# A change to a kernel

A Trainium2 kernel in Tile for eight cores. Each change is traced through the code before it is run; then its result is given, and at the end why.

## The inputs

From the reference program:

~~~python
D_MODEL = 1024
BATCH = 1
SEQ = 512
DEPTH = 2
DEC_BATCH = 1
DEC_SEQ = 512
PAST_LEN = 128
GRID_W = 64
QBLK = 128
N_MEM = 256
EPS = 1e-6
ROPE_THETA = 10000.0
A_HEADS = 8
A_KV_HEADS = 2
A_GROUP = A_HEADS // A_KV_HEADS
A_DIM = 64
B_HEADS = 4
B_DIM = 64
B_VDIM = 2 * B_DIM
A_Q = A_HEADS * A_DIM
A_KV = A_KV_HEADS * A_DIM
B_QK = B_HEADS * 2 * B_DIM
B_V = B_HEADS * B_VDIM
EVEN_IN = A_Q + 2 * A_KV + 2 * B_QK + B_V
EVEN_MIX = A_HEADS * A_DIM + B_HEADS * B_VDIM
C_HEADS = 16
C_Q_RANK = 384
C_KV_RANK = 256
C_NOPE = 64
C_ROPE = 32
C_VDIM = 64
ODD_IN = C_Q_RANK + C_KV_RANK + C_ROPE
C_MIX = C_HEADS * C_VDIM
X_HEADS = 4
X_DIM = D_MODEL // X_HEADS
D_FF = ((-(-8 * D_MODEL // 3) + 255) // 256) * 256
N_EVEN = (DEPTH + 1) // 2
N_ODD = DEPTH // 2
kernel_name = 'hybrid_gqa_diff_mla_encoder'
~~~

The reference program's inputs, by name, type and shape, before any split over the cores:

~~~text
x_prompt: bfloat16 [1, 512, 1024]
x_sample: bfloat16 [1, 512, 1024]
mem_prompt: bfloat16 [1, 256, 1024]
mem_sample: bfloat16 [1, 256, 1024]
norm_mix: bfloat16 [2, 1024]
e_w_in: bfloat16 [1, 1024, 2304]
e_q_norm: bfloat16 [1, 64]
e_k_norm: bfloat16 [1, 64]
e_lam_q1: bfloat16 [1, 64]
e_lam_k1: bfloat16 [1, 64]
e_lam_q2: bfloat16 [1, 64]
e_lam_k2: bfloat16 [1, 64]
e_subln: bfloat16 [1, 128]
e_w_out: bfloat16 [1, 1024, 1024]
o_w_in: bfloat16 [1, 1024, 672]
o_q_norm: bfloat16 [1, 384]
o_kv_norm: bfloat16 [1, 256]
o_w_uq: bfloat16 [1, 384, 1536]
o_w_ukv: bfloat16 [1, 256, 2048]
o_w_out: bfloat16 [1, 1024, 1024]
norm_cross: bfloat16 [2, 1024]
norm_mem: bfloat16 [2, 1024]
w_cq: bfloat16 [2, 1024, 1024]
w_ckv: bfloat16 [2, 1024, 2048]
w_co: bfloat16 [2, 1024, 1024]
norm_ffn: bfloat16 [2, 1024]
w_gu: bfloat16 [2, 1024, 5632]
w_down: bfloat16 [2, 2816, 1024]
final_norm: bfloat16 [1024]
~~~

## The kernel

This version passes the check below. Parts that the changes do not touch are left out, as marked.

~~~python
import contextlib
import functools
import math
import numpy as np
from concourse import mybir, bass
from concourse.masks import make_identity
from concourse.libnrt import (
    TRN2_NUM_CORES_PER_NODE as NODE,
    PhysicalAddress,
    get_dma_mask_from_physical,
    logical_to_physical_core_id,
)
BF = mybir.dt.bfloat16
F16 = mybir.dt.float16
F32 = mybir.dt.float32
AL = mybir.AluOpType
AF = mybir.ActivationFunctionType
AX = mybir.AxisListType
EPS = 1e-6
def input_shard_spec():
    return {
        "o_w_uq": (None, None, ("core_b", "hbm")),
        "o_w_ukv": (None, None, ("core_b", "hbm")),
        "w_down": (None, "hbm", None),
    }
@functools.cache
def plan(group, node_id_4, include_self):
# ... lines 28 to 31 left out
    for lg, ps in enumerate(phys_of):
        first = lg - lg % group
        taken, writes = 0, []
        for q, pd in enumerate(phys_of[first:first + group]):
            if pd == ps and not include_self:
                continue
            free = get_dma_mask_from_physical(ps, pd) & ~taken
# ... lines 39 to 45 left out
def exchange(tc, group, src_of, dst_of, out, include_self=True, expected_ns=None):
    exchange_pieces(tc, group, [(src_of, dst_of, out)], include_self, expected_ns)
# ... lines 48 to 112 left out
def rope_tables():
    S, GW = 512, 64
    f = (np.float32(10000.0) ** (-np.arange(16, dtype=np.float32) / np.float32(16))).astype(np.float32)
    r = np.repeat(np.arange(S // GW, dtype=np.float32), GW)
    c = np.tile(np.arange(GW, dtype=np.float32), S // GW)
    ax = np.concatenate([r[:, None] * f, c[:, None] * f], axis=-1).astype(np.float32)
    lin = (np.arange(S, dtype=np.float32)[:, None] * f).astype(np.float32)
    return ax, lin
class InOrder:
    def __init__(self, tc, eng):
        self.tc, self.eng = tc, eng
    def __getattr__(self, name):
        f = getattr(self.eng, name)
        def call(*a, **k):
            return self.tc.keep_in_program_order(f(*a, **k))
        return call
def kernel(tc, ins, outs):
    nc = tc.nc
    V, A, P, T, SY = nc.vector, nc.scalar, nc.gpsimd, InOrder(tc, nc.tensor), nc.sync
    V2, A2 = InOrder(tc, nc.vector), InOrder(tc, nc.scalar)
    pin = tc.keep_in_program_order
    ax, lin = rope_tables()
    csA = nc.inline_tensor(
        np.tile(np.concatenate([np.cos(ax), np.sin(ax)], -1), (2, 1)).astype(np.float32), name="cs_axial"
# ... lines 137 to 142 left out
    cT4 = nc.inline_tensor((np.tile(cT, (4, 2)) * sc_mla).astype(np.float32), name="cos_t4")
    sT4 = nc.inline_tensor((np.tile(sT, (4, 2)) * sc_mla).astype(np.float32), name="sin_t4")
# ... lines 145 to 167 left out
    ):
        stage = contextlib.ExitStack()
        ep = stage.enter_context(tc.sbuf_pool(name="e", bufs=1))
        def zt(shape, dt, name):
            return e0.tile(shape, dt, name=name)
        def pt(shape, dt, name):
            return cp.tile(shape, dt, name=name)
        def ct(shape, dt, name):
            return ep.tile(shape, dt, name=name)
        def rt(shape, dt, name, bufs=2, tag=None):
            return rp.tile(shape, dt, name=name, tag=tag or name, bufs=bufs)
        def et(shape, dt, name, bufs=2):
            return ep.tile(shape, dt, name=name, tag=name, bufs=bufs)
        def w8():
            return wp.tile([128, 4096], BF, name="w8", tag="w8")
        def mm_t(name="mm"):
            return pp.tile([128, 512], F32, name=name, tag="mm", bufs=4)
        def tp_t(shape, dt, tag="tp"):
            return pp.tile(shape, dt, name=tag, tag=tag, bufs=2)
# ... lines 187 to 192 left out
        def x_load(n, c):
            if c == 0:
                A.dma_start(out=gv0[:], in_=ins["norm_mix"][:, :].rearrange("l (a b) -> (l a) b", b=128))
            for t in range(4):
                (SY, A)[t % 2].dma_start(out=xs[:, t, c * 512:(c + 1) * 512],
                                         in_=ins[n][0, bass.ds(((pid + 1 + t) % 4) * 128, 128), c * 512:(c + 1) * 512])
# ... lines 199 to 202 left out
        def load_in(cols):
            for dst, n, off in cols:
                w_, d0 = (wa, dst) if dst < 384 else (wb, dst - 384)
                SY.dma_start(out=w_[:, :, d0:d0 + n], in_=ew[:, :, bass.ds(off, n)])
# ... lines 207 to 237 left out
        def wload(src, n_a, n_c):
            t = w8()
            v = t[:, 0:n_a * n_c].rearrange("p (a c) -> p a c", a=n_a)
            if guard[0]:
                pin(P.memset(t[:, 0:1], 0.0))
                guard[0] = False
            st = 2 if n_a == 8 else 1
            for a in range(0, n_a, st):
                SY.dma_start(out=v[:, a:a + st], in_=src[:, a:a + st])
            return v
        load_in(((0, 128, j * 128), (128, 64, 512 + (j // 2) * 64), (192, 64, 640 + (j // 2) * 64),
                 (256, 128, 1792 + j * 128)))
        def gv_load():
            for r0, n in ((0, "norm_mem"), (16, "norm_cross"), (32, "norm_ffn")):
                SY.dma_start(out=gv[r0:r0 + 16, :], in_=ins[n][:, :].rearrange("l (a b) -> (l a) b", b=128))
# ... lines 253 to 261 left out
        def load_ckv(l):
            src = ins["w_ckv"][l].rearrange("(a p) c -> p a c", p=128)
            v = w8()[:].rearrange("p (a c) -> p a c", a=8) if l else ct([128, 8, 512], BF, "wckv0")
            SY.dma_start(out=v[:, :, 0:256], in_=src[:, :, bass.ds(j * 256, 256)])
            SY.dma_start(out=v[:, :, 256:512], in_=src[:, :, bass.ds(1024 + j * 256, 256)])
            return v
# ... lines 268 to 274 left out
        def diff_stack():
            for m in range(2):
                ms_ = slice(m * 64, (m + 1) * 64)
                for dst, r0, src in ((dqa, 0, qdh), (dqa, 64, qdl), (dqb, 0, qdh), (dka, 0, kdh), (dka, 64, kdh),
                                     (dkb, 0, kdl)):
                    SY.dma_start(out=dst[r0:r0 + 64, m, :], in_=src[ms_, :])
        def load_sq(ap):
            v = ap.rearrange("(a p) c -> p a c", p=128)
            return [wload(v[:, 0:4, :], 4, 1024), wload(v[:, 4:8, :], 4, 1024)]
        def load_ffn(l):
            gu = ins["w_gu"][l].rearrange("(a p) c -> p a c", p=128)
            par = pid % 2
            gus = []
            for c0, n in ((0, 512), (512, 512), (1024, 384)):
                g = wload(gu[:, :, bass.ds(par * 1408 + c0, n)], 8, n)
                u = wload(gu[:, :, bass.ds(2816 + par * 1408 + c0, n)], 8, n)
                gus.append((g, u))
            dn = ins["w_down"][l].rearrange("(a p) c -> p a c", p=128)
            dns = [wload(dn[:, a:a + n, :], n, 1024) for a, n in ((0, 4), (4, 4), (8, 3))]
            return gus, dns
        def bcast(ap, n, name):
            t = ct([128, n], BF, name)
            SY.dma_start(out=t[:], in_=ap.to_broadcast([128, n]))
            return t
        def rstd_of(mean, w, name):
            r = rt([128, w], F32, name)
            t = rt([128, w], F32, name + "_t")
            V.tensor_scalar(t[:], mean, EPS, None, AL.add)
            P.tensor_tensor(out=r[:], in0=t[:], in1=mhalf[:, 0:w], op=AL.pow)
            return r
        gT = pt([128, 64], F32, "gT")
        def gain_T(src, c0, n):
            gps = tp_t([128, n], BF)
            T.transpose(gps[:], src[:], idb[0:n, 0:n])
            V.tensor_copy(gT[:, c0:c0 + n], gps[:])
# ... lines 310 to 319 left out
        def diff_mm(i, d):
            for k, src in enumerate((xh, xl)):
                T.matmul(dps[i][:], wb[:, d, i * 128:(i + 1) * 128], src[:, d, :],
                         start=(d == 0 and k == 0), stop=(d == 7 and k == 1))
        def small_tables():
            smb = ct([128, 512], F32, "smb")
# ... lines 326 to 338 left out
        def x_T(d):
            ps = tp_t([128, 512], BF, "pv" if d % 2 else "tp")
            for t in range(4):
                T.transpose(ps[:, t * 128:(t + 1) * 128], xs[:, t, d * 128:(d + 1) * 128], idb[:])
            pin(A.activation(xh[:, d, :], ps[:], AF.Copy, scale=gT[:, d:d + 1]))
            pin(V.scalar_tensor_tensor(xl[:, d, :], ps[:], gT[:, d:d + 1], xh[:, d, :], AL.mult, AL.subtract))
# ... lines 345 to 348 left out
        for d in range(4, 8):
            x_T(d)
            diff_mm(0, d - 2)
        sq = rt([128, 1024], BF, "sq", 2, tag="scr")
        sq2 = rt([128, 1024], BF, "sq2", 2, tag="scr")
        ss = ct([128, 4], F32, "ss")
        for t in range(4):
            if t % 2 == 0:
                pin(A.activation(sq[:], xs[:, t, :], AF.Square, scale=1.0 / 32.0, accum_out=ss[:, t:t + 1]))
            else:
                pin(V.tensor_tensor_reduce(sq2[:], xs[:, t, :], xs[:, t, :], 1.0 / 1024.0, 0.0, AL.mult, AL.add, ss[:, t:t + 1]))
        rx = rstd_of(ss[:], 4, "rx")
        def diags(r, n, name):
            ds_ = []
            for t in range(n):
                d_ = ct([128, 128], F32, f"{name}{t}")
                V.tensor_scalar(d_[:], idf[:], r[:, t:t + 1], None, AL.mult)
                ds_.append(d_)
            return ds_
# ... lines 368 to 373 left out
        def bc_rows(ds_, name):
            n = len(ds_)
            o = (ct if name == "rxb" else pt)([128, n * 128], F32, name)
            ps = mm_t()
            for t in range(n):
                T.matmul(ps[:, t * 128:(t + 1) * 128], ones[:], ds_[t][:], start=True, stop=True)
            V.tensor_copy(o[:], ps[:, 0:n * 128])
            return o
        ls = ct([128, 2], F32, "ls")
        V.tensor_reduce(ls[:], lp[:], axis=AX.X, op=AL.add)
        le = ct([128, 2], F32, "le")
        A.activation(le[:], ls[:], AF.Exp)
        nlam = zt([128, 1], F32, "nlam")
        V.tensor_tensor(out=nlam[:], in0=le[:, 1:2], in1=le[:, 0:1], op=AL.subtract)
        V.tensor_scalar(nlam[:], nlam[:], -0.2, None, AL.add)
        qgT = [arena[:, (4 + i) * 512:(5 + i) * 512] for i in range(2)]
        kg1 = arena[:, 6 * 512:7 * 512]
# ... lines 391 to 402 left out
        def mem_T(d):
            ps = tp_t([128, 256], BF, "pv" if d % 2 else "tp")
            for t in range(2):
                T.transpose(ps[:, t * 128:(t + 1) * 128], mem[:, t, d * 128:(d + 1) * 128], idb[:])
            A.activation(mh0[:, d, :], ps[:], AF.Copy, scale=gT[:, 16 + d:17 + d])
            V.scalar_tensor_tensor(ml0[:, d, :], ps[:], gT[:, 16 + d:17 + d], mh0[:, d, :], AL.mult, AL.subtract)
            A.activation(mh1[:, d, :], ps[:], AF.Copy, scale=gT[:, 24 + d:25 + d])
        def mem_stats():
            ssm = ct([128, 2], F32, "ssm")
            A.activation(sq[:], mem[:, 0, :], AF.Square, scale=1.0 / 32.0, accum_out=ssm[:, 0:1])
            V.tensor_tensor_reduce(sq2[:], mem[:, 1, :], mem[:, 1, :], 1.0 / 1024.0, 0.0, AL.mult, AL.add, ssm[:, 1:2])
            rm = rstd_of(ssm[:], 2, "rm")
            rmd = diags(rm, 2, "rmd")
            return rm, rmd
        def diff_out():
            rxb = bc_rows(rxd, "rxb")
            for ps, hi, lo, s in ((dps[0], qdh, qdl, 0.125), (dps[1], kdh, kdl, 1.0)):
                f = et([128, 512], F32, "dqk", 1)
                V.scalar_tensor_tensor(f[:], ps[:], s, rxb[:], AL.mult, AL.mult)
                A.copy(hi[:], f[:])
                V.tensor_tensor(out=lo[:], in0=f[:], in1=hi[:], op=AL.subtract)
        for t in range(4):
# ... lines 425 to 433 left out
            for d in range(8):
                for k, src in enumerate((xh, xl)):
                    T.matmul(ps[:, 0:384], src[:, d, t * 128:(t + 1) * 128], wa[:, d, :],
                             start=(d == 0 and k == 0), stop=(d == 7 and k == 1))
            if t == 0:
                gain_T(gv, 16, 48)
                mem_T(0)
                mem_T(1)
            qk = et([128, 384], F32, "qk")
            A.activation(qk[:], ps[:, 0:384], AF.Copy, scale=rx[:, t:t + 1])
            A.copy(vgh[:, t, 0:64], qk[:, 192:256])
            A.copy(vdh[:, t, :], qk[:, 256:384])
            q3 = qk[:, 0:192].rearrange("p (h c) -> p h c", h=3)
            s3 = et([128, 3, 64], F32, "s3")
            A.activation(s3[:], q3, AF.Square, scale=0.125)
            sh = et([128, 3], F32, "sh")
            V.tensor_reduce(sh[:], s3[:], axis=AX.X, op=AL.add)
            rh = rstd_of(sh[:], 3, "rh")
            for h in range(3):
                V.scalar_tensor_tensor(s3[:, h, :], q3[:, h, :], rh[:, h:h + 1], gqk[h][:, 0:64], AL.mult, AL.mult)
            x0 = s3[:].rearrange("p h (i two) -> p h i two", two=2)[:, :, :, 0]
            x1 = s3[:].rearrange("p h (i two) -> p h i two", two=2)[:, :, :, 1]
            u = [et([128, 3, 32], F32, f"ru{i}") for i in range(4)]
            for i, xx in enumerate((x0, x1, x0, x1)):
                half = (0, 1, 1, 0)[i] * 32
                trig = cs[:, t, half:half + 32].unsqueeze(1).to_broadcast([128, 3, 32])
                (V if i < 2 else P).tensor_tensor(out=u[i][:], in0=xx, in1=trig, op=AL.mult)
            ro = et([128, 3, 64], F32, "ro")
            rv = ro[:].rearrange("p h (i two) -> p h i two", two=2)
            V.tensor_tensor(out=rv[:, :, :, 0], in0=u[0][:], in1=u[1][:], op=AL.subtract)
            P.tensor_tensor(out=rv[:, :, :, 1], in0=u[2][:], in1=u[3][:], op=AL.add)
            P.tensor_tensor(out=vgl[:, t, 0:64], in0=qk[:, 192:256], in1=vgh[:, t, 0:64], op=AL.subtract)
            P.tensor_tensor(out=vdl[:, t, :], in0=qk[:, 256:384], in1=vdh[:, t, :], op=AL.subtract)
# ... lines 467 to 471 left out
        def gqa_T():
            for i, dst in enumerate((qgT[0], qgT[1], kg1)):
                ps = tp_t([128, 512], F16)
                for t in range(4):
                    T.transpose(ps[:, t * 128:(t + 1) * 128], qk16[:, t, i, :], id16[:])
                V.tensor_copy(dst[:], ps[:])
            ps = tp_t([128, 512], F16)
            for t in range(4):
                T.transpose(ps[0:64, t * 128:(t + 1) * 128], qk16[:, t, 3, 0:64], id16[:])
            V.tensor_copy(kg2[0:64, :], ps[0:64, :])
        rmb = bc_rows(rmd, "rmb")
        def cross_kv(l, srcs, w, kv, parts=range(4)):
            for b in [b for b in range(2) if b in parts]:
                ps = mm_t()
                for k, src in enumerate(srcs):
                    for d in range(8):
                        T.matmul(ps[:, 0:256], w[:, d, b * 128:(b + 1) * 128], src[:, d, :],
                                 start=(d == 0 and k == 0), stop=(d == 7 and k == len(srcs) - 1))
                if l == 0:
                    f = et([128, 256], F32, "kvf")
                    V.scalar_tensor_tensor(f[:], ps[:, 0:256], 0.0625, rmb[:], AL.mult, AL.mult)
                    A.copy(kv[:, 0, b, :], f[:])
# ... lines 494 to 496 left out
            for t in [t for t in range(2) if t + 2 in parts]:
                ps = mm_t()
                for d in range(8):
                    for k, src in enumerate(srcs):
                        T.matmul(ps[:, 0:256], src[:, d, t * 128:(t + 1) * 128], w[:, d, 256:512],
                                 start=(d == 0 and k == 0), stop=(d == 7 and k == len(srcs) - 1))
                A.activation(kv[:, 2 - l, t, :], ps[:, 0:256], AF.Copy, scale=rm[:, t:t + 1])
        kv0 = rt([128, 3, 2, 256], F16, "kv0", 3, tag="x")
        def a0_scores(qt, u):
            qs = slice(qt * 128, (qt + 1) * 128)
            S = mm_t()
            if u < 2:
                T.matmul(S[:], qgT[u][:, qs], kg1[:], start=True, stop=False)
                T.matmul(S[:], qgT[u][0:64, qs], kg2[0:64, :], start=False, stop=True)
                return S
            m = u - 2
            T.matmul(S[:], dqa[:, m, qs], dka[:, m, :], start=True, stop=False)
            T.matmul(S[:], dqb[0:72, m, qs], dkb[0:72, m, :], start=False, stop=False)
            T.matmul(S[:, qs], id16[:], near_s[:], start=False, stop=True)
            return S
        def a0_max(qt, u, S):
            nm = rt([128, 1], F32, "nm", 6)
            V2.tensor_reduce(nm[:], S[:], axis=AX.X, op=AL.max, negate=True)
            return nm
        def a0_exp(qt, u, S, nm):
            if u < 2:
                p = et([128, 512], F16, "p16", 4)
                A2.activation(p[:], S[:], AF.Exp, bias=nm[:])
                return p, None
            p = rt([128, 512], F32, "p0", 2, tag="scr") if qt == 0 else et([128, 512], F32, "p32", 3)
            sm = rt([128, 1], F32, "sm", 4)
            A2.activation(p[:], S[:], AF.Exp, bias=nm[:], accum_out=sm[:])
            return p, sm
        cross_kv(0, (mh0, ml0), wckv[0], kv0, (0, 1, 2))
        S0 = [a0_scores(0, u) for u in (2, 3)]
        pr0 = [a0_exp(0, u, S, a0_max(0, u, S)) for u, S in zip((2, 3), S0)]
        cross_kv(0, (mh0, ml0), wckv[0], kv0, (3,))
        gqa_T()
        S0.append(a0_scores(0, 0))
        kva0 = pt([128, 4, 3, 2, 256], F16, "kva0")
        exchange(tc, 4, lambda q: kv0[:], lambda r, q: kva0[:, r], kva0[:], expected_ns=8000)
        stage.close()
        wp = stack.enter_context(tc.sbuf_pool(name="w", bufs=10, reuse_waits="tile"))
        stage = contextlib.ExitStack()
        ep = stage.enter_context(tc.sbuf_pool(name="e2", bufs=1, reuse_waits="tile"))
        eo = ins["e_w_out"][0]
        w_eo = []
        for b in range(2):
            t_ = w8()
            v_ = t_[:].rearrange("p (a c) -> p a c", a=4)
            for u in range(4):
                SY.dma_start(out=v_[:, u, :], in_=eo[bass.ds(((pid + 1 + u) % 4) * 128 + b * 512, 128), :])
            w_eo.append(v_)
        w_cq, w_co, w_ffn = [], [], []
        def transpose_p(p, nb, dt, ident):
            ps = tp_t([128, nb * 128], dt)
            for k in range(nb):
                T.transpose(ps[:, k * 128:(k + 1) * 128], p[:, k * 128:(k + 1) * 128], ident[:])
            return ps
        ot = [pt([128, 2, 2, 128], F16, f"ot{t}") if t == 3 else ct([128, 2, 2, 128], F16, f"ot{t}") for t in range(4)]
        ora = [pt([128, 2, 2, 128], F16, f"ora{t}") for t in range(3)]
        def send0(t):
            send_on(tc, t, ot[t][:], ora[2 - t][:])
            guard[0] = True
            if t == 0:
                w_cq.append(load_sq(ins["w_cq"][0]))
            elif t == 1:
                w_co.append(load_sq(ins["w_co"][0]))
            else:
                w_ffn.append(load_ffn(0))
        acc = {}
        def a0_turn(qt, u, p, sm):
            if u < 2:
                tps = transpose_p(p, 4, F16, id16)
                pT = et([128, 512], F16, "pT", 3)
                A2.copy(pT[:], tps[:])
                return (pT,)
            tps = transpose_p(p, 4, F32, idf)
            ph = et([128, 512], F16, "ph", 3)
            pl = et([128, 512], F16, "pl", 3)
            A2.copy(ph[:], tps[:])
            V2.tensor_tensor(out=pl[:], in0=tps[:], in1=ph[:], op=AL.subtract)
            return ph, pl, sm
        def a0_values(qt, u, *pt_):
            if u < 2:
                if u == 0:
                    acc[qt]["og"] = tp_t([128, 2, 65], F32, "pv")
                og, of = acc[qt]["og"], acc[qt]["of"]
                for k in range(4):
                    for i, vv in enumerate((vgh, vgl)):
                        T.matmul(og[:, u, :], pt_[0][:, k * 128:(k + 1) * 128], vv[:, k, :],
                                 start=(k == 0 and i == 0), stop=(k == 3 and i == 1))
                if u == 1:
                    rg = et([128, 2, 1], F32, "rg")
                    V2.reciprocal(rg[:], og[:, :, 64:65])
                    V2.tensor_tensor(out=of[:, 0:128].rearrange("p (a b) -> p a b", a=2), in0=og[:, :, 0:64],
                                     in1=rg[:].to_broadcast([128, 2, 64]), op=AL.mult)
                    st = acc.pop(qt)
                    oh = et([128, 2, 256], F16, "oh")
                    def fin0():
                        V2.scalar_tensor_tensor(of[:, 128:256], st["od"][:], st["ro"][:], gsub8[:], AL.mult, AL.mult)
                    def copy0():
                        A2.copy(oh[:, 0, :], of[:])
                    def fin1():
                        V2.tensor_tensor(out=oh[:, 1, :], in0=of[:], in1=oh[:, 0, :], op=AL.subtract)
                    def fin2():
                        tps = tp_t([128, 2, 2, 128], F16)
                        for b in range(2):
                            for k in range(2):
                                T.transpose(tps[:, b, k, :], oh[:, k, b * 128:(b + 1) * 128], id16[:])
                        A2.copy(ot[qt][:], tps[:])
                    fins = [(0, fin0), (1, copy0), (2, fin1), (3, fin2)]
                    if qt < 3:
                        fins.append((4, functools.partial(send0, qt)))
                    return fins
                return []
            ph, pl, sm = pt_
            r = et([128, 1], F32, "rs", 4)
            V2.reciprocal(r[:], sm[:])
            if u == 2:
                acc[qt] = {"of": et([128, 256], F32, "of"), "od_": tp_t([128, 2, 128], F32, "pv"), "r0": r}
            od_ = acc[qt]["od_"]
            o = od_[:, u - 2, :]
            for k in range(4):
                ks = slice(k * 128, (k + 1) * 128)
                T.matmul(o, ph[:, ks], vdh[:, k, :], start=(k == 0), stop=False)
                T.matmul(o, ph[:, ks], vdl[:, k, :], start=False, stop=False)
                T.matmul(o, pl[:, ks], vdh[:, k, :], start=False, stop=(k == 3))
            if u == 3:
                od = et([128, 128], F32, "od")
                nr = et([128, 1], F32, "nr")
                V2.tensor_tensor(out=nr[:], in0=r[:], in1=nlam[:], op=AL.mult)
                V2.tensor_scalar(od[:], od_[:, 0, :], acc[qt]["r0"][:], None, AL.mult)
                V2.scalar_tensor_tensor(od[:], od_[:, 1, :], nr[:], od[:], AL.mult, AL.add)
                od2 = et([128, 128], F32, "od2")
                so = et([128, 1], F32, "so")
                V2.tensor_tensor_reduce(od2[:], od[:], od[:], 1.0 / 128.0, 0.0, AL.mult, AL.add, so[:])
                acc[qt]["od"], acc[qt]["ro"] = od, rstd_of(so[:], 1, "ro_")
            return []
        def pipeline(order, scores, smax, sexp, turn, values, ahead, fill=None, drain=None, extra={}, begun=None):
            units = [(qt, u) for qt in range(4) for u in order]
            n = len(units)
            S, done = begun or ([], [])
            S += [scores(*units[i]) for i in range(len(S), ahead)]
            nm, probs, turned, later = {}, dict(enumerate(done)), [], []
            def mx(i):
                nm[i] = smax(*units[i], S[i])
            def ex(i):
                probs[i] = sexp(*units[i], S[i], nm[i])
            for i in range(len(done), ahead - 1):
                mx(i)
                ex(i)
            if fill:
                fill()
            for i in range(n + 1):
                k = i + ahead - 1
                if i - n in extra:
                    extra[i - n]()
                if k < n:
                    mx(k)
                if i < n:
                    turned.append(turn(*units[i], *probs[i]))
                if k < n:
                    ex(k)
                if k + 1 < n:
                    S.append(scores(*units[k + 1]))
                for _, f in [x_ for x_ in later if x_[0] <= i]:
                    f()
                later = [x_ for x_ in later if x_[0] > i]
                if i > 0:
                    later += [(i + d_, f) for d_, f in values(*units[i - 1], *turned[i - 1])]
                    for _, f in [x_ for x_ in later if x_[0] <= i]:
                        f()
                    later = [x_ for x_ in later if x_[0] > i]
            drain()
            for _, f in later:
                f()
        PIECES = ((0, 512), (512, 256), (768, 256))
        def proj_part(pss, terms, lo_, hi_):
            for (c0, n), ps in zip(PIECES, pss):
                for i in range(lo_, hi_):
                    T.matmul(ps[:, 0:n], terms[i][0], terms[i][1][:, c0:c0 + n], start=(i == 0),
                             stop=(i == len(terms) - 1))
        terms0 = [((ora + [ot[3]])[u][:, b, k, :], w_eo[b][:, u, :]) for u in (2, 1, 0, 3) for b in range(2) for k in range(2)]
        pss0 = []
        def drain0():
            pss0.extend([mm_t() for _ in range(3)])
            proj_part(pss0, terms0, 0, 8)
        pipeline((2, 3, 0, 1), a0_scores, a0_max, a0_exp, a0_turn, a0_values, 3, drain=drain0, begun=(S0, pr0))
        stage.close()
        ep = stack.enter_context(tc.sbuf_pool(name="late", bufs=1, reuse_waits="tile"))
        def wrow(w, i):
            return w[i // 4][:, i % 4, :]
        def residual_T(xin, terms, goff, hl=False, scale=None, pss=None, begun=0, mid=None, post=None, nxt=None):
            x = rt([128, 1024], F32, "x", 3)
            ss_ = rt([128, 3], F32, "ssx")
            hT = rt([128, 1280], F16, "hT") if goff is not None else None
            hv = hT[:, 0:1024].rearrange("p (a b) -> p a b", a=8) if goff is not None else None
            lo = rt([128, 8, 128], F16, "hTl", 4, tag="big2") if hl else None
            xg32 = rt([128, 8, 128], F32, "xg32", 3, tag="x") if hl else None
            back, squares = [], []
            for pi, (c0, n) in enumerate(PIECES):
                ps = mm_t() if pss is None else pss[pi]
                for i in range(begun, len(terms)):
                    l_, w = terms[i]
                    T.matmul(ps[:, 0:n], l_, w[:, c0:c0 + n], start=(i == 0), stop=(i == len(terms) - 1))
                xp = x[:, c0:c0 + n]
                if scale is None:
                    V.tensor_tensor(out=xp, in0=xin[:, c0:c0 + n], in1=ps[:, 0:n], op=AL.add)
                else:
                    V2.scalar_tensor_tensor(xp, ps[:, 0:n], scale[:], xin[:, c0:c0 + n], AL.mult, AL.add)
                if post:
                    post(c0, n, xp)
                if mid and pi == 0:
                    mid()
                for f in back:
                    f()
                back = []
                def turn_x(c0=c0, n=n):
                    nb, d0 = n // 128, c0 // 128
                    tp = tp_t([128, nb, 128], F32)
                    for d in range(nb):
                        T.transpose(tp[:, d, :], x[:, c0 + d * 128:c0 + (d + 1) * 128], idf[:])
                    if hl:
                        prods = []
                        for d in range(0, nb, 2):
                            g = gT[:, goff + d0 + d:goff + d0 + d + 2].unsqueeze(2).to_broadcast([128, 2, 128])
                            pr = xg32[:, d0 + d:d0 + d + 2, :]
                            V.tensor_tensor(out=pr, in0=tp[:, d:d + 2], in1=g, op=AL.mult)
                            prods.append((pr, slice(d0 + d, d0 + d + 2)))
                        for pr, dd in prods:
                            A.copy(hv[:, dd, :], pr)
                            V.tensor_tensor(out=lo[:, dd, :], in0=pr, in1=hv[:, dd, :], op=AL.subtract)
                    elif c0 == 512:
                        for d in range(nb):
                            A.activation(hv[:, d0 + d, :], tp[:, d, :], AF.Copy, scale=gT[:, goff + d0 + d:goff + d0 + d + 1])
                    else:
                        g = gT[:, goff + d0:goff + d0 + nb].unsqueeze(2).to_broadcast([128, nb, 128])
                        V.tensor_tensor(out=hv[:, d0:d0 + nb, :], in0=tp[:], in1=g, op=AL.mult)
                if goff is not None:
                    back.append(turn_x)
                if post and pi == 2:
                    V2.scalar_tensor_tensor(ss_[:, 0:1], ss_[:, 0:1], EPS, ss_[:, 1:2], AL.add, AL.add)
                def square(pi=pi, n=n, xp=xp):
                    scr = rt([128, 512], F32, "scr", 2)
                    A.activation(scr[:, 0:n], xp, AF.Square, scale=1.0 / 32.0, accum_out=ss_[:, pi:pi + 1])
                if hl:
                    squares.append(square)
                else:
                    square()
            if nxt:
                nxt([hT, hv, lo])
            for f in back:
                f()
            for f in squares:
                f()
            if post:
                return ss_
            st = rt([128, 1], F32, "ssum")
            V.tensor_reduce(st[:], ss_[:], axis=AX.X, op=AL.add)
            r = rstd_of(st[:], 1, "rx1")
            return x, [hT, hv, lo, st], r
        DR = ((0, 4), (4, 6), (6, 8))
        def q_mm(l, hs, h, ps, drs):
            srcs = [hs[1], hs[2]] if l == 0 else [hs[1]]
            for a_, b_ in drs:
                for k, src in enumerate(srcs):
                    for cb in range(2):
                        c0 = h * 256 + cb * 128
                        for d in range(a_, b_):
                            T.matmul(ps[:, cb * 128:(cb + 1) * 128], wrow(w_cq[l], d)[:, c0:c0 + 128],
                                     src[:, d, :], start=(d == 0 and k == 0 and cb == 0),
                                     stop=(d == 7 and k == len(srcs) - 1 and cb == 1))
        def cross_begin(l, qp, hs):
            qp += [mm_t(), mm_t()]
            for h in range(2):
                q_mm(l, hs, h, qp[h], DR[:1])
        def cross(l, x, hs, rx_, qp, nxt):
            hl = l == 0
            qh = rt([128, 8, 128], F16, "cqh", 4, tag="big2")
            ql = rt([128, 8, 128], F16, "cql", 4, tag="big2") if hl else None
            oT = rt([128, 8, 128], F16, "oT", 4, tag="big2")
            kva, ki, li, vi = (kva0, 0, 1, 2) if l == 0 else (kva1, 0, None, 1)
            def q_out(h, ps):
                v = ps[:, 0:256].rearrange("p (a b) -> p a b", a=2)
                A.copy(qh[:, h * 2:h * 2 + 2, :], v)
                if hl:
                    V.tensor_tensor(out=ql[:, h * 2:h * 2 + 2, :], in0=v, in1=qh[:, h * 2:h * 2 + 2, :],
                                    op=AL.subtract)
            def scores(h):
                S = mm_t()
                prs = [(qh, ki), (qh, li), (ql, ki)] if hl else [(qh, ki)]
                seq = [(a_, kva[:, h, b_, cb, :], cb) for a_, b_ in prs for cb in range(2)]
                for i, (a_, kk, cb) in enumerate(seq):
                    T.matmul(S[:, 0:256], a_[:, h * 2 + cb, :], kk, start=(i == 0), stop=(i == len(seq) - 1))
                mx = rt([128, 1], F32, "cmx", 4)
                V.tensor_reduce(mx[:], S[:, 0:256], axis=AX.X, op=AL.max)
                nm = rt([128, 1], F32, "cnm", 4)
                V.tensor_scalar(nm[:], mx[:], rx_[:], -1.0, AL.mult, AL.mult)
                p = rt([128, 256], F32, "cp", 3)
                sm = rt([128, 1], F32, "csm", 4)
                A.activation(p[:], S[:, 0:256], AF.Exp, bias=nm[:], scale=rx_[:], accum_out=sm[:])
                r = rt([128, 1], F32, "crs", 4)
                V.reciprocal(r[:], sm[:])
                pn = rt([128, 256], F16, "cpn", 4)
                V.tensor_scalar(pn[:], p[:], r[:], None, AL.mult)
                return pn
            def turn(pn):
                tps = transpose_p(pn, 2, F16, id16)
                pT = rt([128, 256], F16, "cpT", 3)
                V.tensor_copy(pT[:], tps[:])
                return pT
            def values(h, pT):
                o = tp_t([128, 2, 128], F32, "pv")
                for b in range(2):
                    for m in range(2):
                        T.matmul(o[:, b, :], kva[:, h, vi, m, b * 128:(b + 1) * 128],
                                 pT[:, m * 128:(m + 1) * 128], start=(m == 0), stop=(m == 1))
                A.copy(oT[:, h * 2:h * 2 + 2, :], o[:])
            for h in range(2):
                q_mm(l, hs, h, qp[h], DR[1:2])
            for h in range(2):
                q_mm(l, hs, h, qp[h], DR[2:])
                q_out(h, qp[h])
            pns, pTs = {}, {}
            def q_all(h):
                ps = mm_t()
                q_mm(l, hs, h, ps, ((0, 8),))
                q_out(h, ps)
            pns[0] = scores(0)
            q_all(2)
            pns[1] = scores(1)
            q_all(3)
            pns[2] = scores(2)
            pTs[0] = turn(pns[0])
            pns[3] = scores(3)
            pTs[1] = turn(pns[1])
            values(0, pTs[0])
            values(1, pTs[1])
            terms = [(oT[:, d, :], wrow(w_co[l], d)) for d in range(8)]
            pss = [mm_t() for _ in range(3)]
            proj_part(pss, terms, 0, 4)
            pTs[2] = turn(pns[2])
            pTs[3] = turn(pns[3])
            values(2, pTs[2])
            values(3, pTs[3])
            return residual_T(x, terms, 48 + 8 * l, pss=pss, begun=4, nxt=nxt)
        def gu_mm(l, ps, hvs, h0, n, drs):
            gus = w_ffn[l][0]
            for a_, b_ in drs:
                for i in range(n):
                    c0 = ((h0 + i) % 4) * 128
                    for k in range(2):
                        w = gus[(h0 + i) // 4][k]
                        for d in range(a_, b_):
                            T.matmul(ps[:, k, i, :], w[:, d, c0:c0 + 128], hvs[:, d, :],
                                     start=(d == 0 and i == 0 and k == 0), stop=(d == 7 and i == n - 1 and k == 1))
        def gu_t():
            return pp.tile([128, 2, 2, 128], F32, name="gu", tag="mm", bufs=4)
        def ffn_begin(l, g0, hs):
            g0.append(gu_t())
            gu_mm(l, g0[0], hs[1], 0, 2, DR[:1])
        def ffn(l, x, hs, rx_, goff, g0, post=None, nxt=None):
            hT = hs[0]
            diag = rt([128, 128], F32, "diag", 1)
            V.tensor_scalar(diag[:], idf[:], rx_[:], None, AL.mult)
            hp = arena[:, 3088:4368]
            def swap():
                rps = tp_t([128, 128], F32)
                T.matmul(rps[:], ones[:], diag[:], start=True, stop=True)
                A.copy(hT[:, 1024:1280].bitcast(F32), rps[:])
                hT32, hp32 = hT[:].bitcast(F32), hp.bitcast(F32)
                exchange(tc, 2, lambda q: hT32, lambda r, q: hp32, hp32, include_self=False)
            gus, dns = w_ffn[l]
            act = arena[:, 0:2816].rearrange("p (s h t) -> p s h t", s=2, h=11)
            hv = [t[:, 0:1024].rearrange("p (a b) -> p a b", a=8) for t in (hT, hp)]
            row = [t[:, 1024:1280].bitcast(F32).unsqueeze(1) for t in (hT, hp)]
            def gu(slot, h0, n, ps=None):
                if ps is None:
                    ps = gu_t()
                    gu_mm(l, ps, hv[slot], h0, n, ((0, 8),))
                rb = row[slot].to_broadcast([128, n, 128])
                gs = et([128, 2, 128], F32, "gs")
                th = et([128, 2, 128], F32, "th")
                V.tensor_tensor(out=gs[:, 0:n], in0=ps[:, 0, 0:n, :], in1=rb, op=AL.mult)
                A.activation(th[:, 0:n], gs[:, 0:n], AF.Tanh, scale=0.5)
                V.scalar_tensor_tensor(th[:, 0:n], th[:, 0:n], 1.0, gs[:, 0:n], AL.add, AL.mult)
                V.scalar_tensor_tensor(act[:, slot, h0:h0 + n, :], th[:, 0:n], 0.5, ps[:, 1, 0:n, :], AL.mult, AL.mult)
            gu_mm(l, g0[0], hv[0], 0, 2, DR[1:2])
# ... lines 886 to 893 left out
            for n in range(2):
                if n == 1:
                    gu(0, 10, 1)
                    if post:
                        sd0 = rt([128, 1], F32, "sd")
                        A2.activation(sd0[:], ones[:, 0:1], AF.Sqrt)
# ... lines 900 to 907 left out
            def join(n):
                sl = slice(n * 512, (n + 1) * 512)
                V2.scalar_tensor_tensor(xr[:, sl], recv[n][:], rx_[:], x[:, sl], AL.mult, AL.add)
            join(0)
            return residual_T(xr, [(act[:, 0, hb, :], wrow(dns, hb)) for hb in range(11)], goff, scale=rx_,
                              mid=functools.partial(join, 1), post=post, nxt=nxt)
        qp = []
        st_ = residual_T(xo, terms0, 32, hl=True, pss=pss0, begun=8, nxt=functools.partial(cross_begin, 0, qp))
# ... lines 916 to 943 left out
        def mla_c(drs, hs):
            if not cs_ps:
                cs_ps.extend([mm_t(), mm_t(), mm_t()])
            for a_, b_ in drs:
                for ps, o_, n in zip(cs_ps, (640, 0, 384), (32, 384, 256)):
                    for d in range(a_, b_):
                        T.matmul(ps[:, 0:n], hs[1][:, d, :], wrow(w_oi, d)[:, o_:o_ + n],
                                 start=(d == 0), stop=(d == 7))
# ... lines 952 to 955 left out
        em = rt([128, 1], F32, "em")
        V.tensor_scalar(em[:], hs[3][:], EPS, EPS, AL.add, AL.mult)
        def c_var(ps, n, out):
            st = rt([128, 1], F32, "cst")
            scr = rt([128, 512], F32, "scr", 2)
            A.activation(scr[:, 0:n], ps[:, 0:n], AF.Square, scale=float(1.0 / math.sqrt(n)), accum_out=st[:])
            P.tensor_tensor(out=out, in0=st[:], in1=em[:], op=AL.add)
        cKo = ct([128, 384], F16, "cKo")
        cQo = ct([128, 384], F16, "cQo")
# ... lines 965 to 971 left out
        V.tensor_tensor(out=ko[:, :, 0], in0=kt[0][:], in1=kt[1][:], op=AL.subtract)
        V.tensor_tensor(out=ko[:, :, 1], in0=kt[2][:], in1=kt[3][:], op=AL.add)
        V.tensor_scalar(c16[:, 640:768].rearrange("p (r c) -> p r c", r=4),
                        kro[:].unsqueeze(1).to_broadcast([128, 4, 32]), rx_[:], None, AL.mult)
        tq = rt([128, 1], F32, "tq")
        c_var(c1, 384, tq[:])
# ... lines 978 to 1003 left out
        def after_send(t):
            send_on(tc, t, otm[t][:], orm[2 - t][:])
            guard[0] = True
            if t < 2:
                w_co[1].append(wload(co1[:, t * 4:t * 4 + 4, :], 4, 1024))
            else:
                w_ffn.append(load_ffn(1))
# ... lines 1011 to 1026 left out
        pr1, pr2 = mm_t(), mm_t()
        for b in range(3):
            T.matmul(pr1[:], wrp[:, b].rearrange("p h c -> p (h c)"), cQ[:, :, b, :], start=(b == 0), stop=(b == 2))
        for b in range(3):
            T.matmul(pr2[:], wsw[:, b].rearrange("p h i two -> p (h i two)"), cQ[:, :, b, :],
                     start=(b == 0), stop=(b == 2))
        r1 = rt([128, 512], F32, "r1", 2, tag="scr")
        r2 = rt([128, 512], F32, "r2", 2, tag="scr")
        V2.tensor_tensor(out=r1[:], in0=pr1[:], in1=cosT[:], op=AL.mult)
        V2.tensor_tensor(out=r2[:], in0=pr2[:], in1=sinT[:], op=AL.mult)
        rr = ct([128, 512], F16, "rr")
        V2.tensor_tensor(out=rr[:], in0=r1[:], in1=r2[:], op=AL.add)
        def q_rope(i):
            V2.tensor_copy(qh_[i][64:96, :], rr[32 * i:32 * i + 32, :])
        q_rope(0)
        for pr_ in range(2):
            ps = mm_t()
            for b in range(3):
                T.matmul(ps[:], wqn[:, b, pr_ * 2:pr_ * 2 + 2].rearrange("p h c -> p (h c)"), cQ[:, :, b, :],
                         start=(b == 0), stop=(b == 2))
            for k in range(2):
                A.activation(qh_[pr_ * 2 + k][0:64, :], ps[64 * k:64 * k + 64, :], AF.Copy, scale=float(sc_mla))
        for i in range(4):
            P.tensor_copy(
                kh_[i][64:96, :].rearrange("p (a b) -> p a b", a=4), cK[64:96, :, 2, :])
        for pr_ in range(2):
            ps = mm_t()
            for b in range(2):
                T.matmul(ps[:], wkn[:, b, pr_ * 2:pr_ * 2 + 2].rearrange("p h c -> p (h c)"),
                         cK[:, :, b, :], start=(b == 0), stop=(b == 1))
            V2.tensor_copy(kh_[pr_ * 2][0:64, :], ps[0:64, :])
            for i in ((1, 2), (3,))[pr_]:
                q_rope(i)
            A.copy(kh_[pr_ * 2 + 1][0:64, :], ps[64:128, :])
        vm = ct([128, 4, 4, 65], F16, "vm")
        P.memset(vm[:, :, :, 64:65], 1.0)
        def mla_v():
            for t in range(4):
                ps = mm_t()
                for b in range(2):
                    T.matmul(ps[:, 0:256], cK[:, t, b, :],
                             wukv[:, b, :].rearrange("p (h c) -> p h c", c=128)[:, :, 64:128], start=(b == 0), stop=(b == 1))
                (A.copy if t % 2 else V.tensor_copy)(vm[:, t, :, 0:64], ps[:, 0:256].rearrange("p (h c) -> p h c", c=64))
        otm = [ct([128, 2, 128], F16, f"otm{t}") for t in range(4)]
        orm = [ct([128, 2, 128], F16, f"orm{t}") for t in range(3)]
        accm = {}
        def mla_scores(qt, i):
            qs = slice(qt * 128, (qt + 1) * 128)
            S = mm_t()
            T.matmul(S[:], qh_[i][0:96, qs], kh_[i][0:96, :], start=True, stop=True)
            return S
        def mla_max(qt, i, S):
            mx = rt([128, 1], F32, "mmx", 6)
            V2.tensor_reduce(mx[:], S[:], axis=AX.X, op=AL.max, negate=True)
            return mx
        def mla_exp(qt, i, S, nm):
            p = et([128, 512], F16, "p16", 4)
            A2.activation(p[:], S[:], AF.Exp, bias=nm[:])
            return (p,)
        def mla_turn(qt, i, p):
            tps = transpose_p(p, 4, F16, id16)
            pT = rt([128, 512], F16, "pT", 3)
            if i % 2 == 1:
                A2.copy(pT[:], tps[:])
            else:
                V2.tensor_copy(pT[:], tps[:])
            return (pT,)
        def mla_values(qt, i, pT):
            if i == 0:
                accm[qt] = (et([128, 256], F16, "om"), tp_t([128, 4, 65], F32, "pv"))
            om, o = accm[qt]
            for k in range(4):
                T.matmul(o[:, i, :], pT[:, k * 128:(k + 1) * 128], vm[:, k, i, :], start=(k == 0), stop=(k == 3))
            if i == 3:
                ro4 = rt([128, 4, 1], F32, "ro4")
                V2.reciprocal(ro4[:], o[:, :, 64:65])
                V2.tensor_tensor(out=om[:].rearrange("p (h c) -> p h c", c=64), in0=o[:, :, 0:64],
                                 in1=ro4[:].to_broadcast([128, 4, 64]), op=AL.mult)
                def fin():
                    tps = tp_t([128, 2, 128], F16)
                    for b in range(2):
                        T.transpose(tps[:, b, :], om[:, b * 128:(b + 1) * 128], id16[:])
                    A2.copy(otm[qt][:], tps[:])
                if qt == 3:
                    return [(1, fin)]
                return [(1, fin), (2, functools.partial(after_send, qt))]
            return []
        terms = [((orm + [otm[3]])[u][:, b, :], wrow(w_oo, u * 2 + b)) for u in (2, 1, 0, 3) for b in range(2)]
        pss = []
        def drain():
            pss.extend([mm_t() for _ in range(3)])
            proj_part(pss, terms, 0, 4)
        pipeline((0, 1, 2, 3), mla_scores, mla_max, mla_exp, mla_turn, mla_values, 3, mla_v, drain)
        qp = []
        st_ = residual_T(x, terms, 40, pss=pss, begun=4, nxt=functools.partial(cross_begin, 1, qp))
        g0 = []
        st_ = cross(1, *st_, qp, functools.partial(ffn_begin, 1, g0))
        xg = rt([128, 1280], F16, "xg", 2, tag="hT")
        def gain(c0, n, xp):
            V2.tensor_tensor(out=xg[:, c0:c0 + n], in0=xp, in1=g_fin[:, c0:c0 + n], op=AL.mult)
        st = ffn(1, *st_, None, g0, post=gain)
        sd = rt([128, 1], F32, "sd")
        A.activation(sd[:], st[:, 2:3], AF.Sqrt, bias=st[:, 0:1])
        rf = rt([128, 1], F32, "rf")
        V.reciprocal(rf[:], sd[:])
        yas = [w8()[:].bitcast(F16).rearrange("p (a c) -> p a c", a=8) for _ in range(2)]
        dsts = [yas[0], yas[1][:, :, 0:256], yas[1][:, :, 256:512]]
        rg = ct([128, 8], F32, "rg8")
        pieces = [(xg[:, c0:c0 + n], functools.partial(lambda d, q: d[:, q], d), d)
                  for (c0, n), d in zip(PIECES, dsts)]
        pieces.append((rf[:], lambda q: rg[:, q:q + 1], rg[:]))
        gather0(tc, pieces)
        yo = [w8()[:].rearrange("p (a c) -> p a c", a=8) for _ in range(2)]
        with tc.If(pid == 0):
            for n in range(2):
                for b, q0, q1 in ((0, 0, 1), (0, 1, 3), (0, 3, 4), (1, 4, 8)) if n == 0 else ((0, 0, 4), (1, 4, 8)):
                    for q in range(q0, q1):
                        r_ = rg[:, q:q + 1]
                        if q == 7 or (n, q) in ((0, 6), (1, 3)):
                            A.activation(yo[n][:, q, :], yas[n][:, q, :], AF.Copy, scale=r_)
                        else:
                            V.tensor_scalar(yo[n][:, q, :], yas[n][:, q, :], r_, None, AL.mult)
                    SY.dma_start(
                        out=outs[b][0].rearrange("(j p) d -> p j d", p=128)[:, q0 - 4 * b:q1 - 4 * b, n * 512:(n + 1) * 512],
                        in_=yo[n][:, q0:q1, :],
                    )
~~~

## The check

Each version is built for the chip and then run in the instruction-level simulator with its race detector on. The run must end, and the outputs must be finite and agree with the reference within bounds. A version can fail by a data race, a semaphore race, a deadlock, NaN or inf, wrong values, a read of memory that it has not written, or a refusal by the build. The simulator fills memory that was never written with NaN and refuses most reads of bytes that still belong to an earlier tile. Tile gives a tile its slot at its first write; tiles of one tag take their slots in the order in which the code first writes them, while other ready work may be reordered; a deadlock over slots is found when the kernel is built.

## Change 1, to the kernel above

~~~diff
--- before.py
+++ after.py
@@ -587,10 +587,8 @@
                         T.matmul(og[:, u, :], pt_[0][:, k * 128:(k + 1) * 128], vv[:, k, :],
                                  start=(k == 0 and i == 0), stop=(k == 3 and i == 1))
                 if u == 1:
-                    rg = et([128, 2, 1], F32, "rg")
-                    V2.reciprocal(rg[:], og[:, :, 64:65])
                     V2.tensor_tensor(out=of[:, 0:128].rearrange("p (a b) -> p a b", a=2), in0=og[:, :, 0:64],
-                                     in1=rg[:].to_broadcast([128, 2, 64]), op=AL.mult)
+                                     in1=og[:, :, 64:65].to_broadcast([128, 2, 64]), op=AL.divide)
                     st = acc.pop(qt)
                     oh = et([128, 2, 256], F16, "oh")
                     def fin0():
@@ -705,6 +703,9 @@
                     V.tensor_tensor(out=xp, in0=xin[:, c0:c0 + n], in1=ps[:, 0:n], op=AL.add)
                 else:
                     V2.scalar_tensor_tensor(xp, ps[:, 0:n], scale[:], xin[:, c0:c0 + n], AL.mult, AL.add)
+                if post and pi == 2:
+                    sq2_ = rt([128, 512], F32, "scr", 2)
+                    V2.tensor_tensor_reduce(sq2_[:, 0:n], xp, xp, 1.0 / 1024.0, 0.0, AL.mult, AL.add, ss_[:, 2:3])
                 if post:
                     post(c0, n, xp)
                 if mid and pi == 0:
@@ -738,6 +739,8 @@
                 if post and pi == 2:
                     V2.scalar_tensor_tensor(ss_[:, 0:1], ss_[:, 0:1], EPS, ss_[:, 1:2], AL.add, AL.add)
                 def square(pi=pi, n=n, xp=xp):
+                    if post and pi == 2:
+                        return
                     scr = rt([128, 512], F32, "scr", 2)
                     A.activation(scr[:, 0:n], xp, AF.Square, scale=1.0 / 32.0, accum_out=ss_[:, pi:pi + 1])
                 if hl:
@@ -796,10 +799,8 @@
                 p = rt([128, 256], F32, "cp", 3)
                 sm = rt([128, 1], F32, "csm", 4)
                 A.activation(p[:], S[:, 0:256], AF.Exp, bias=nm[:], scale=rx_[:], accum_out=sm[:])
-                r = rt([128, 1], F32, "crs", 4)
-                V.reciprocal(r[:], sm[:])
                 pn = rt([128, 256], F16, "cpn", 4)
-                V.tensor_scalar(pn[:], p[:], r[:], None, AL.mult)
+                V.tensor_scalar(pn[:], p[:], sm[:], None, AL.divide)
                 return pn
             def turn(pn):
                 tps = transpose_p(pn, 2, F16, id16)
@@ -1098,10 +1099,8 @@
             for k in range(4):
                 T.matmul(o[:, i, :], pT[:, k * 128:(k + 1) * 128], vm[:, k, i, :], start=(k == 0), stop=(k == 3))
             if i == 3:
-                ro4 = rt([128, 4, 1], F32, "ro4")
-                V2.reciprocal(ro4[:], o[:, :, 64:65])
                 V2.tensor_tensor(out=om[:].rearrange("p (h c) -> p h c", c=64), in0=o[:, :, 0:64],
-                                 in1=ro4[:].to_broadcast([128, 4, 64]), op=AL.mult)
+                                 in1=o[:, :, 64:65].to_broadcast([128, 4, 64]), op=AL.divide)
                 def fin():
                     tps = tp_t([128, 2, 128], F16)
                     for b in range(2):
~~~

### Trace

1. Hunks in diff order.
 - a0_values, u == 1: the tile `rg` and its reciprocal go. The `tensor_tensor` into `of[:, 0:128]` now takes `og[:, :, 64:65].to_broadcast([128, 2, 64])` as in1, with `AL.divide`.
 - residual_T loop: for `post and pi == 2`, a `[128, 512]` F32 tile of tag "scr" and a `V2.tensor_tensor_reduce` into `ss_[:, 2:3]`.
 - square(): returns at once for `post and pi == 2`, so one ScalarE Square goes.
 - cross scores: tile `r` (tag "crs") and its reciprocal go. `tensor_scalar(pn, p, sm, None, AL.divide)` replaces the multiply.
 - mla_values, i == 3: `ro4` and its reciprocal go. The multiply becomes a divide with in1 = `o[:, :, 64:65].to_broadcast([128, 4, 64])`.

2. First hunk, shapes and writers. `og` comes from `tp_t([128, 2, 65], F32, "pv")`, a tile of `pp`, and `T.matmul(og[:, u, :], ...)` writes it. TensorE writes only PSUM, so `og` is in PSUM. It takes 2*65*4 = 520 bytes, one bank. At qt = 0 the units run 2, 3, 0, 1. u = 0 is unit 2 and writes `og[:, 0, :]` with 4*2 matmuls, and u = 1 is unit 3 and writes `og[:, 1, :]`. Its values are called at i = 4, where the changed instruction is emitted. Its read follows both groups by tile dependence, so no byte of `og` is read unwritten and no order is lost. The `start` of u = 1 clears bits in the bank but not the data of u = 0, whose group is already complete.

3. Same instruction, operand memory. Before: in0 `og[:, :, 0:64]` in PSUM and in1 `rg` in SBUF (tile of `ep`, opened by `sbuf_pool`). After: in0 and in1 are both slices of `og`. Is that legal for VectorE? The Trainium skill's PSUM page allows a VectorE instruction at most one tensor input from PSUM, and says that given two, the second is read as zeros with no error reported. The exemptions are pointer scalars and two MATCH_VALUE_LOAD pairs. in1 here is not a pointer scalar. It is broadcast to `[128, 2, 64]` because the divisor differs between the two heads, so it is a full tensor stream. The exemption does not apply, and the operand set is outside the rule.

4. What follows from step 3 if the instruction executes under that rule: in1 is zero everywhere, so `of[:, 0:128]` becomes a division by zero, inf or NaN, in all 128 partitions. `copy0` then puts it in `oh`, `fin2` transposes it into `ot[qt]`, and `send0` carries it to the other cores. If instead the builder or simulator enforces the operand rule, the kernel stops at this instruction, before any value exists. No printed line shows which of the two it does, so both remain open.

5. Removed reciprocal, waits. `V2.reciprocal(rg[:], og[:, :, 64:65])` was a VectorE read of `og` right before the multiply. The multiply read `og` itself, so the wait on the matmuls is still needed by the new instruction and Tile derives it from that access. The pool tag "rg" has no other user: the late `rg` uses name "rg8". The divide op itself: the vector page names an iterative divide in the ALU, for `Reciprocal`.

6. residual_T with post. Only `ffn(1, ..., post=gain)` passes it, with goff None, so `hl` is False and `square()` runs directly. Trip pi = 0, c0 = 0, n = 512: x is written by V2, then Square into `ss_[:, 0:1]` using "scr" slot 1. Trip pi = 1, c0 = 512, n = 256: Square into `ss_[:, 1:2]`, slot 2. Trip pi = 2, c0 = 768, n = 256: `sq2_` is a third "scr" tile with two slots, so it waits for the release of pi = 0's tile, whose only accessor is the Square on ScalarE.

7. Can that wait close a cycle? The pinned V2 reduce waits on the Square of pi = 0. That Square waits on xp of pi = 0, written by an earlier V2 instruction, and on its own slot, held by earlier tiles of the tag. The Square is issued through `A`, not pinned behind anything later. The edges all point to earlier code, so no cycle appears here. "scr" also carries the earlier `sq`, `r1`, `p0` tiles of 1024 BF or 512 F32, 2048 bytes each, so the slot size does not grow.

8. Values of that hunk. `xp` is in SBUF (`x` from `rt`), and using it as both inputs starts both in the same quadrant, so the two-SBUF-input hazard of different quadrants does not arise. The scale 1/1024 matches Square with scale 1/32. `ss_[:, 2:3]` has exactly one writer now, since `square` returns for pi = 2. Then `scalar_tensor_tensor(ss_[:, 0:1], ss_[:, 0:1], EPS, ss_[:, 1:2], ...)` reads columns 0 and 1, both written by ScalarE on trips 0 and 1. The final Sqrt reads column 2 and bias column 0. The sum is unchanged.

9. cross scores. `p` and `sm` are SBUF tiles, and `sm` is written by the `accum_out` of Exp. `tensor_scalar` takes `sm[:]` as a `[P, 1]` pointer scalar in fp32, in the same quadrant as `p`. p divided by sm, both fp32, written as F16, equals p times 1/sm to rounding. Softmax sums are at least 1 near the row maximum, so no zero divisor arises. Removing "crs" frees bytes only. This place is clear of the operand rule of step 3.

10. mla_values. `o` is `tp_t([128, 4, 65], F32, "pv")`, 1040 bytes, written by matmul, in PSUM. In0 `o[:, :, 0:64]` and in1 `o[:, :, 64:65]` broadcast to `[128, 4, 64]` are both PSUM. i = 3 at qt = 0 is the first occurrence. The fault of step 3 recurs, four times per run here and four times in the first stage. The column 64 of `vm` is written by `P.memset(vm[:, :, :, 64:65], 1.0)`, so the denominators themselves are valid; the way they are read is what fails.

11. Weighing. Hunks 2 and 3 close on steps 6 to 8, and hunk 4 is clear of the operand rule. The two PSUM-by-PSUM divides are the fault, and the first one traced is in a0_values at u = 1, qt = 0. It holds on every schedule, since the operand placement is fixed in code. It breaks a stated hardware operand rule, so the likeliest first failure is a refusal of that instruction by the build. If it gets through and the simulator mimics the chip, division by zero yields inf or NaN; if the simulator simply reads both operands, this rule would not stop the version. The forecast is a refusal at `V2.tensor_tensor(..., op=AL.divide)` on `og`, with NaN or inf second.

Verdict before the run: the build refuses it (chance of passing: 12 in 100).

### Result

The version was refused by the build.

~~~text
AssertionError: tensor_tensor: in0 and in1 cannot both be in PSUM; an instruction reads at most one non-scalar input from PSUM (copy one to SBUF first)
~~~

## Why change 1 failed

Another version passed the same check. Against the failing version:

~~~diff
--- before.py
+++ after.py
@@ -587,8 +587,10 @@
                         T.matmul(og[:, u, :], pt_[0][:, k * 128:(k + 1) * 128], vv[:, k, :],
                                  start=(k == 0 and i == 0), stop=(k == 3 and i == 1))
                 if u == 1:
+                    rg = et([128, 2, 1], F32, "rg")
+                    V2.reciprocal(rg[:], og[:, :, 64:65])
                     V2.tensor_tensor(out=of[:, 0:128].rearrange("p (a b) -> p a b", a=2), in0=og[:, :, 0:64],
-                                     in1=og[:, :, 64:65].to_broadcast([128, 2, 64]), op=AL.divide)
+                                     in1=rg[:].to_broadcast([128, 2, 64]), op=AL.mult)
                     st = acc.pop(qt)
                     oh = et([128, 2, 256], F16, "oh")
                     def fin0():
@@ -799,8 +801,10 @@
                 p = rt([128, 256], F32, "cp", 3)
                 sm = rt([128, 1], F32, "csm", 4)
                 A.activation(p[:], S[:, 0:256], AF.Exp, bias=nm[:], scale=rx_[:], accum_out=sm[:])
+                r = rt([128, 1], F32, "crs", 4)
+                V.reciprocal(r[:], sm[:])
                 pn = rt([128, 256], F16, "cpn", 4)
-                V.tensor_scalar(pn[:], p[:], sm[:], None, AL.divide)
+                V.tensor_scalar(pn[:], p[:], r[:], None, AL.mult)
                 return pn
             def turn(pn):
                 tps = transpose_p(pn, 2, F16, id16)
@@ -1099,8 +1103,10 @@
             for k in range(4):
                 T.matmul(o[:, i, :], pT[:, k * 128:(k + 1) * 128], vm[:, k, i, :], start=(k == 0), stop=(k == 3))
             if i == 3:
+                ro4 = rt([128, 4, 1], F32, "ro4")
+                V2.reciprocal(ro4[:], o[:, :, 64:65])
                 V2.tensor_tensor(out=om[:].rearrange("p (h c) -> p h c", c=64), in0=o[:, :, 0:64],
-                                 in1=o[:, :, 64:65].to_broadcast([128, 4, 64]), op=AL.divide)
+                                 in1=ro4[:].to_broadcast([128, 4, 64]), op=AL.mult)
                 def fin():
                     tps = tp_t([128, 2, 128], F16)
                     for b in range(2):
~~~

The deciding rule is in the message: `tensor_tensor` may not take both `in0` and `in1` from PSUM. The Trainium skill's PSUM page gives the same limit of one PSUM tensor input per VectorE instruction, with pointer scalars not counted.

In `a0_values`, `og` is `tp_t([128, 2, 65], F32, "pv")`, a tile of `pp` written by `T.matmul`, and TensorE writes only PSUM. The change passes `in0=og[:, :, 0:64]` together with `in1=og[:, :, 64:65].to_broadcast([128, 2, 64])`. The broadcast to `[128, 2, 64]` leaves in1 a tensor input, not a pointer scalar.

`mla_values` does the same with `o`, shape `[128, 4, 65]`, and `in1=o[:, :, 64:65].to_broadcast([128, 4, 64])`. The message names neither line. The first refused is likely the one in `a0_values`, whose `pipeline` call is traced earlier.

The first and third hunks of the repair cure it. `rg` and `ro4` are SBUF tiles, each filled by `V2.reciprocal` with one PSUM input, and the multiply then has only in0 in PSUM. The illegal operand pair is gone, not hidden.

The second hunk restores the multiply by `r` in `scores`, where `pn`, `p` and `sm` are all SBUF tiles from `rt`. It does not bear on the message.

On a chip. The build refuses this version, so no program exists and nothing reaches a chip.

The trace in hindsight. Step 3 decided it: it placed both slices of `og` in PSUM, noted that the broadcast in1 is no pointer scalar, and applied the one-input rule. Its facts hold. Only step 6 gives a wrong reason for a true conclusion: `hl` is False because `ffn` leaves it at the default of `residual_T`, not because `goff` is None.

Step 4 left open whether the builder enforces the rule; the result settles that it does, so the NaN path and, in step 11, the case that the simulator simply reads both operands drop out. Step 10's second instance in `mla_values` is real, and the passing version lacks it.

Steps 6 to 8, on `sq2_` and `ss_[:, 2:3]`, gain support: that hunk stays in the version that passed. The divide by `sm`, cleared of the operand rule in step 9, was reverted as well, so that form alone is not run.

To carry over. When a VectorE reciprocal and multiply are fused into one `tensor_tensor` divide, check the memory of both tensor inputs. If numerator and broadcast denominator are slices of one PSUM tile, the removed SBUF reciprocal tile was what kept the instruction legal.
